# A change to a kernel

A Trainium2 kernel in Tile for eight cores. Each change is traced through the code before it is run; then its result is given, and at the end why.

## The inputs

From the reference program:

~~~python
D_MODEL = 1024
BATCH = 1
SEQ = 256
DEPTH = 1
CONV_DIM = D_MODEL
CONV_WIDTH = 31
GMLP_DIM = D_MODEL
GMLP_HEADS = 8
GMLP_HEAD_DIM = GMLP_DIM // GMLP_HEADS
CHUNK = 128
N_EXPERTS = 32
TOP_K = 4
D_EXPERT = D_MODEL
SWIGLU_ALPHA = 1.702
SWIGLU_LIMIT = 7.0
MOE_BLOCK = 256
LN_EPS = 1e-5
DEEPNORM_ALPHA = (2.0 * DEPTH) ** 0.25
DEEPNORM_BETA = (8.0 * DEPTH) ** -0.25
N_MOD = 6
IN_WIDTHS = (CONV_DIM, CONV_DIM, GMLP_DIM, GMLP_DIM, D_MODEL, D_MODEL)
IN_DIM = sum(IN_WIDTHS)
IN_SPLITS = tuple(int(s) for s in np.cumsum(IN_WIDTHS)[:-1])
kernel_name = "conformer_gmlp_moe_deepnorm_block"
_first_inputs = setup_float32
_narrow_inputs = setup_float32
~~~

The reference program's inputs, by name, type and shape, before any split over the cores:

~~~text
x: bfloat16 [1, 256, 1024]
c: bfloat16 [1, 1024]
w_ada: bfloat16 [1, 1024, 6144]
b_ada: bfloat16 [1, 6144]
w_in: bfloat16 [1, 1024, 6144]
b_in: bfloat16 [1, 6144]
conv_w: bfloat16 [1, 31, 1024]
conv_b: bfloat16 [1, 1024]
ln_a_g: bfloat16 [1, 1024]
ln_a_b: bfloat16 [1, 1024]
w_pa: bfloat16 [1, 1024, 1024]
b_pa: bfloat16 [1, 1024]
ln_v_g: bfloat16 [1, 1024]
ln_v_b: bfloat16 [1, 1024]
w_s: bfloat16 [1, 8, 128, 128]
b_s: bfloat16 [1, 8, 128]
w_pb: bfloat16 [1, 1024, 1024]
b_pb: bfloat16 [1, 1024]
w_out: bfloat16 [1, 1024, 1024]
b_out: bfloat16 [1, 1024]
post1_g: bfloat16 [1, 1024]
post1_b: bfloat16 [1, 1024]
w_router: bfloat16 [1, 1024, 32]
b_router: bfloat16 [1, 32]
w_up: bfloat16 [1, 32, 1024, 2048]
b_up: bfloat16 [1, 32, 2048]
w_down: bfloat16 [1, 32, 1024, 1024]
b_down: bfloat16 [1, 32, 1024]
post2_g: bfloat16 [1, 1024]
post2_b: bfloat16 [1, 1024]
~~~

## The kernel

This version passes the check below. Parts that the changes do not touch are left out, as marked.

~~~python
import numpy as np
import ml_dtypes
from concourse import bass, mybir
F32 = mybir.dt.float32
BF16 = mybir.dt.bfloat16
ACT = mybir.ActivationFunctionType
OP = mybir.AluOpType
AXX = mybir.AxisListType.X
EIGHT = ("core_a", "core_b", "hbm")
FOUR = ("core_a", "core_b")
ALPHA = 2.0 ** 0.25
EPS = 1e-5
LIMIT = 7.0
SW_ALPHA = 1.702
NPF = 2
NDY = 15
NBUF = 11
NS = NPF + NDY
KT = 8
CW = 31
def input_shard_spec():
    return {
        "c": (None, EIGHT),
        "w_ada": (None, EIGHT, None),
        "conv_w": (None, None, EIGHT),
        "conv_b": (None, EIGHT),
        "ln_a_g": (None, EIGHT),
        "ln_a_b": (None, EIGHT),
        "ln_v_g": (None, EIGHT),
        "ln_v_b": (None, EIGHT),
        "w_s": (None, EIGHT, None, None),
        "b_s": (None, EIGHT, None),
        "w_pa": (None, EIGHT, None),
        "w_pb": (None, EIGHT, None),
        "w_down": (None, None, FOUR, None),
    }
def _tables():
    i = np.arange(128)
    ident = np.eye(128)
    sel = np.zeros((128, 2, 32))
    for b in range(2):
        for p in range(128):
            sel[p, b, 2 * (p % 16) + b] = 1.0
    mask = (i[:, None] <= i[None, :]).astype(np.float64)
    rsel = np.zeros((128, 2, 128))
    for h in range(2):
        for m in range(128):
            rsel[2 * (m // 32) + h, h, m] = 1.0
    bf = np.concatenate([ident, sel.reshape(128, 64), mask, rsel.reshape(128, 256)], axis=1)
    blk = (i[:, None] % 32 == i[None, :] % 32) / 1024.0
    f32 = blk
    e = np.arange(32)
    par = np.zeros((2, 32, 100))
    free = (e >= 2 * NPF).astype(np.float64)
    for p in range(2):
        before = (e[:, None] < e[None, :]) if p == 0 else (e[:, None] > e[None, :])
        tri = free[:, None] * before
        wgt = np.where(e >= 2 * NPF, 1.0, np.where(e // NPF == p, -1.0, 1.0))
        par[p, :, 0:32] = 2 * tri - wgt[:, None]
        par[p, :, 32:64] = tri
        for i in range(NPF):
            par[p, p * NPF + i, 64 + i] = 1.0
        par[p, :, 72:72 + NDY] = np.arange(NDY)[None, :]
        par[p, :, 96] = e
        par[p, :, 97] = free
        par[p, :, 98] = p - 2
    return bf.astype(ml_dtypes.bfloat16), f32.astype(np.float32), par.astype(ml_dtypes.bfloat16)
def kernel(tc, ins, outs):
    nc = tc.nc
    V, S, T, G = nc.vector, nc.scalar, nc.tensor, nc.gpsimd
    tb_np, tf_np, tp_np = _tables()
    tab_b = nc.inline_tensor(tb_np, name="tab_b")
    tab_f = nc.inline_tensor(tf_np, name="tab_f")
# ... lines 74 to 77 left out
    tok = nc.sync.snap(pid * 32)
    par = nc.sync.snap(pid % 2)
    pre0 = nc.sync.snap((pid % 2) * NPF)
    from contextlib import ExitStack
    with ExitStack() as top:
        per = top.enter_context(tc.sbuf_pool(name="per", bufs=1))
        w1 = top.enter_context(tc.sbuf_pool(name="w1", bufs=NPF))
        mix = ExitStack()
        mix.enter_context(
            tc.manual_schedule(
                engines={
                    mybir.EngineType.PE,
                    mybir.EngineType.Pool,
                    mybir.EngineType.DVE,
                    mybir.EngineType.Activation,
                }
            )
        )
        mx = mix.enter_context(tc.sbuf_pool(name="mx", bufs=1))
        wk4 = mix.enter_context(tc.sbuf_pool(name="wk4", bufs=4))
        wk = mix.enter_context(tc.sbuf_pool(name="wk", bufs=2))
        ps = mix.enter_context(tc.psum_pool(name="ps", bufs=7))
        def P(pool, shape, dt, name):
            return pool.tile(shape, dt, name=name)
        def bank(shape, dt, name):
            return ps.tile(shape, dt, name=name, tag="bank")
        cB = P(per, [128, 576], BF16, "cB")
        cF = P(per, [128, 128], F32, "cF")
        ident = cB[:, 0:128]
        mask = cB[:, 192:320]
        blk = cF[:, 0:128]
        def selb(b):
            return cB[:, 128 + 32 * b : 160 + 32 * b]
        e1 = P(mx, [128, 8, 16], F32, "e1")
        e1b = P(mx, [128, 8, 32], F32, "e1b")
        e2 = P(mx, [128, 8, 8], F32, "e2")
        eg = P(mx, [128, 2, 256], BF16, "eg")
        e3a = P(mx, [128, 2, 1024], BF16, "e3a")
        e3b = P(mx, [128, 2, 1024], BF16, "e3b")
        e5 = P(per, [128, 8, 256], BF16, "e5")
        e6 = P(per, [32, 8, 32], BF16, "e6")
        e7 = P(per, [128, 2, 1024], BF16, "e7")
        e8 = P(per, [128, 8, 256], BF16, "e8")
        recvs = [e1, e1b, e2, eg, e3a, e3b, e5, e6, e7, e8]
        cc = top.enter_context(
            tc.collective(replica_groups=[list(range(8))], shared_outs=[t[:] for t in recvs], sems=10)
        )
        sem_of = {id(t): cc.sems[i] for i, t in enumerate(recvs)}
        def send(dst, src, **kw):
            sem = sem_of[id(dst)]
            n = cc.remote_dma_broadcast_einops(dst[:], src, remote_sem=sem, **kw)
            cc.wait_inc(sem, n, acquire=[dst[:]])
        chain = []
        def bulk(out, in_, depth=3, after=None):
            h = nc.sync.dma_start(out=out, in_=in_)
            if after is not None:
                tc.add_manual_dep(
                    h.ins,
                    after.ins.name,
                    mybir.DependencyInfo(mybir.DependencyClass.Sync, mybir.DependencyReason.DATA),
                )
            elif len(chain) >= depth:
                tc.add_manual_dep(
                    h.ins,
                    chain[-depth].ins.name,
                    mybir.DependencyInfo(mybir.DependencyClass.Sync, mybir.DependencyReason.DATA),
                )
            chain.append(h)
        ccol = P(mx, [128, 1], BF16, "ccol")
        nc.sync.dma_start(out=ccol[:], in_=ins["c"][:, :].rearrange("o d -> d o"))
        wada = P(mx, [128, 6144], BF16, "wada")
        wada_d = ins["w_ada"][0]
        xt = P(mx, [128, 2, 1024], BF16, "xt")
        xd = ins["x"][0]
        for b in range(2):
            nc.scalar.dma_start(out=xt[:, b], in_=xd[128 * b : 128 * b + 128, :])
        crows = P(mx, [31, 128], BF16, "crows")
        nc.scalar.dma_start(out=crows[:], in_=ins["conv_w"][0])
        nc.gpsimd.dma_start(out=cB[:], in_=tab_b[:, :])
        for h in range(2):
            nc.sync.dma_start(out=wada[:, 1024 * h : 1024 * h + 1024], in_=wada_d[:, 1024 * h : 1024 * h + 1024])
# ... lines 159 to 161 left out
        nc.gpsimd.dma_start(out=arows[56:64, :], in_=ins["b_pb"][0].rearrange("(a c) -> a c", a=8))
        onesb = P(mx, [128, 128], BF16, "onesb")
        V.memset(onesb[:], 1.0)
        mhalf = P(per, [128, 8], F32, "mhalf")
        V.memset(mhalf[:], -0.5)
        epsf = P(per, [1, 131], F32, "epsf")
        V.memset(epsf[:, 0:128], 1.0)
        V.memset(epsf[:, 128:131], 0.0)
        V.memset(epsf[:, 129:130], EPS)
        zpad = P(mx, [128, 286], BF16, "zpad")
        V.memset(zpad[:, 0:30], 0.0)
        warm = P(mx, [128, 8], F32, "warm")
        S.activation(warm[:], mhalf[:], ACT.Sigmoid)
        rhsw = P(mx, [128, 512], BF16, "rhsw")
        V.memset(rhsw[:], 0.0)
        wps = ps.tile([128, 512], F32, name="wps", tag="warm", bufs=1)
        def spin(n):
            for _ in range(n):
                T.matmul(wps[:], lhsT=rhsw[:, 0:128], rhs=rhsw[:], start=True, stop=True)
        spin(9)
        xbs = P(mx, [128, 2, 2, 6], F32, "xbs")
        xmv = P(mx, [128, 2, 2], F32, "xmv")
        xve = P(mx, [128, 2], F32, "xve")
        def xstat(b):
            for h in range(2):
                V.bn_stats(xbs[:, b, h], xt[:, b, 512 * h : 512 * h + 512])
        xstat(0)
        csg = P(mx, [128, 1], F32, "csg")
        S.activation(csg[:], ccol[:], ACT.Sigmoid)
        cs = P(mx, [128, 1], BF16, "cs")
        V.tensor_mul(cs[:], ccol[:], csg[:])
# ... lines 193 to 196 left out
        for i in range(16):
            T.matmul(mp[:, i : i + 1], lhsT=wada[:, 128 * i : 128 * i + 128], rhs=cs[:], start=True, stop=True)
        mpo = P(mx, [128, 16], F32, "mpo")
        mpo_i = S.copy(mpo[:], mp[:])
        send(e1, mpo[:], repeat="R p f -> S p R f")
        win = P(mx, [128, 6, KT, 128], BF16, "win")
        wind = ins["w_in"][0].rearrange("(k p) c -> p k c", p=128)
        b6 = ins["b_in"][0].rearrange("(s c) -> s c", s=6)
# ... lines 205 to 209 left out
        for s in (1, 0):
            bulk(win[:, s], wind[:, :, bass.ds(s * 1024 + col, 128)], after=mpo_i if s else None, depth=1)
        bulk(win[:, 3], wind[:, :, bass.ds(3 * 1024 + col, 128)])
        for s in (2, 4, 5):
# ... lines 214 to 292 left out
        for j in range(12, 24):
            V.tensor_scalar(diag[:, j], ident, cT[:, j : j + 1], None, OP.mult)
        def proj(s, name):
            o = bank([128, 256], F32, name)
            for i, k in enumerate((0, 2, 4, 6, 1, 3, 5, 7)):
                T.matmul(o[:], lhsT=win[:, s, k], rhs=hT[:, k], start=i == 0, stop=i == KT - 1)
            return o
        def tok_block(ap, b):
            return ap.rearrange("p (m w) -> p w m", w=2)[:, b]
        pg = proj(1, "pg")
        sg = wk4.tile([128, 256], F32, name="sg", tag="t")
# ... lines 304 to 316 left out
        ev = wk4.tile([128, 2, 128], F32, name="ev", tag="t")
        S.activation(ev[:], vp[:], ACT.Erf, scale=0.5 ** 0.5)
        vh2 = wk4.tile([128, 2, 128], F32, name="vh2", tag="t")
# ... lines 320 to 336 left out
        for b in range(2):
            junk = wk.tile([128, 128], F32, name="junk%d" % b, tag="junk")
            S.activation(junk[:], g2[:, b], ACT.Square, scale=1.0 / 32, accum_out=st[:, 6 + b : 7 + b])
        zc = P(mx, [128, 2, 128], F32, "zc")
        for b in range(2):
            V.tensor_scalar(zc[:, b], zp[b][:], 1.0 / 1024, 0.0, OP.mult, OP.add, accum_out=st[:, b : b + 1])
            junk = wk.tile([128, 128], F32, name="junkc%d" % b, tag="junk")
            S.activation(junk[:], zp[b][:], ACT.Square, scale=1.0 / 32, accum_out=st[:, 2 + b : 3 + b])
        send(e2, st[:], repeat="R p f -> S p R f")
        up = proj(2, "up")
        gp = bank([128, 2, 256], F32, "gp")
        for b in range(2):
            for k in range(KT):
                T.matmul(gp[:, b], lhsT=tok_block(hT[:, k], b), rhs=win[:, 4:6, k], start=k == 0, stop=False)
            T.matmul(gp[:, b], lhsT=onesb[0:1, :], rhs=brow[:, 4:6], start=False, stop=True)
        ub = wk4.tile([128, 256], F32, name="ub", tag="t")
        V.tensor_scalar(ub[:], up[:], bin_[2], None, OP.add)
        eu = wk4.tile([128, 256], F32, name="eu", tag="t")
        S.activation(eu[:], ub[:], ACT.Erf, scale=0.5 ** 0.5)
        rT_ps = bank([128, 4], BF16, "rT_ps")
        T.transpose(rT_ps[:], rows[:], ident[0:4, 0:4])
        rT = P(mx, [128, 4], F32, "rT")
        S.copy(rT[:], rT_ps[:])
        lag, lab, lvg, lvb = [rT[:, i : i + 1] for i in range(4)]
        wc_ps = bank([128, 128], BF16, "wc_ps")
        T.transpose(wc_ps[:], ws[:], ident)
        sgo = P(mx, [128, 2, 256], BF16, "sgo")
        S.activation(sgo[:], gp[:], ACT.Sigmoid)
        tot = P(mx, [128, 8], F32, "tot")
        tot_i = V.tensor_reduce(tot[:], e2[:].rearrange("p r f -> p f r"), AXX, OP.add)
        for k in range(2, KT):
            bulk(wout[:, k], ins["w_out"][0][128 * k : 128 * k + 128, :], after=tot_i if k == 2 else None)
        bup = P(mx, [32, 2, 256], BF16, "bup")
        for h in range(2):
            nc.sync.dma_start(out=bup[:, h], in_=ins["b_up"][0][:, bass.ds(h * 1024 + qcol, 256)])
        tpar = P(mx, [32, 100], BF16, "tpar")
        nc.sync.dma_start(out=tpar[:], in_=tab_p[bass.ds(par, 1)].rearrange("o e c -> (o e) c"))
        tv = tot[:].rearrange("p (w q b) -> p w q b", w=2, q=2)
        m2 = P(mx, [128, 2, 2], F32, "m2")
        V.tensor_mul(m2[:], tv[:, :, 0], tv[:, :, 0])
        vr = P(mx, [128, 2, 2], F32, "vr")
        V.scalar_tensor_tensor(vr[:], tv[:, :, 1], EPS, m2[:], OP.add, OP.subtract)
        u2 = P(mx, [128, 256], F32, "u2")
        V.scalar_tensor_tensor(u2[:], eu[:], 1.0, ub[:], OP.add, OP.mult)
        wcT = P(mx, [128, 128], BF16, "wcT")
        V.tensor_mul(wcT[:], wc_ps[:], mask)
        rs_ps = bank([128, 128], F32, "rs_ps")
        T.matmul(rs_ps[:], lhsT=onesb[:], rhs=wcT[:], start=True, stop=True)
        bs_ps = bank([128, 128], F32, "bs_ps")
        T.matmul(bs_ps[:], lhsT=onesb[0:1, :], rhs=bsrow[:], start=True, stop=True)
        bs_sb = P(mx, [128, 128], F32, "bs_sb")
        S.activation(bs_sb[:], bs_ps[:], ACT.Copy, scale=0.5)
        lvh = P(mx, [128, 2], F32, "lvh")
        V.tensor_scalar(lvh[:], rT[:, 2:4], 0.5, None, OP.mult)
        Bt = P(mx, [128, 128], F32, "Bt")
        V.scalar_tensor_tensor(Bt[:], rs_ps[:], lvh[:, 1:2], bs_sb[:], OP.mult, OP.add)
        rstd = P(mx, [128, 2, 2], F32, "rstd")
        nmr = P(mx, [128, 2, 2], F32, "nmr")
# ... lines 395 to 401 left out
        V.scalar_tensor_tensor(nmr[:, 0], tv[:, 0, 0], -1.0, rstd[:, 0], OP.mult, OP.mult)
        def evac(i, dst, src):
            if i % 2:
                S.copy(dst, src)
            else:
                V.tensor_copy(dst, src)
        def reduce_cols(rcv, name):
            o = bank([128, KT, 32], F32, name)
            for k in range(KT):
                for b in range(2):
                    T.matmul(
                        o[:, k],
                        lhsT=rcv[:, b, 128 * k : 128 * k + 128],
                        rhs=selb(b),
                        start=b == 0,
                        stop=b == 1,
                    )
            return o
# ... lines 420 to 427 left out
        zs = wk4.tile([128, 256], F32, name="zs", tag="t")
        S.activation(zs[:], zt[0][:].rearrange("p b t -> p (b t)"), ACT.Sigmoid, bias=lab, scale=lag)
        V.scalar_tensor_tensor(nmr[:, 1], tv[:, 1, 0], -1.0, rstd[:, 1], OP.mult, OP.mult)
        zl_ = wk4.tile([128, 256], F32, name="zl_", tag="t")
# ... lines 432 to 443 left out
        for g in range(2):
# ... lines 445 to 452 left out
            sgT.append(t)
        def colb(c):
            return aT[:, c : c + 8].unsqueeze(2).broadcast_to([128, 8, 32])
        mc = P(mx, [128, KT, 32], F32, "mc")
# ... lines 457 to 459 left out
        G.tensor_add(mc[:], mc[:], mc2[:])
        def partial_out(src, w, name, engs):
            yp = P(mx, [128, 2, 1024], BF16, name)
            outs_ = []
            for b in range(2):
                for n in range(2):
                    o = bank([128, 512], F32, name + "%d%d" % (b, n))
                    T.matmul(o[:], lhsT=tok_block(src, b), rhs=w[:, 512 * n : 512 * n + 512], start=True, stop=True)
                    outs_.append((engs[2 * b + n], yp[:, b, 512 * n : 512 * n + 512], o[:]))
            return yp, outs_
# ... lines 470 to 475 left out
        mt = wk4.tile([128, 2, 128], F32, name="mt", tag="t")
# ... lines 477 to 522 left out
        def load_static(i, after=None):
            wu = w1.tile([128, KT, 512], BF16, name="wu%d" % i, tag="wu")
            wd = w1.tile([128, 2, 1024], BF16, name="wd%d" % i, tag="wd")
# ... lines 526 to 543 left out
        yb = reduce_cols(e3a, "yb")
# ... lines 545 to 550 left out
        for k in range(KT):
            for j in range(4):
# ... lines 553 to 558 left out
                )
        def reduce_tokens(dst, rcv):
            for j in range(4):
                for b in range(2):
                    T.matmul(
                        dst[32 * j : 32 * j + 32, :],
                        lhsT=selb(b),
                        rhs=rcv[:, b, 256 * j : 256 * j + 256],
                        start=b == 0,
                        stop=b == 1,
                    )
        def ln_stats(pool, pspool, src, acc, name, tag=None):
            sq = wk4.tile([128, 256], F32, name=name + "sq", tag="t") if pool is mx else P(pool, [128, 256], F32, name + "sq")
            o = pspool.tile([128, 3], F32, name=name + "ps", tag=tag)
            T.matmul(o[:], lhsT=epsf[0:1, 0:128], rhs=epsf[0:1, 128:131], start=True, stop=False)
            S.activation(sq[:], src, ACT.Square, accum_out=acc[:, 1:2])
            V.tensor_scalar(acc[:, 2:3], acc[:, 0:1], -1.0, None, OP.mult)
            T.matmul(o[:], lhsT=blk, rhs=acc[:], start=False, stop=True)
            m = P(pool, [128, 1], F32, name + "m")
            V.tensor_scalar(m[:], o[:, 0:1], o[:, 2:3], o[:, 1:2], OP.mult, OP.add)
            r = P(pool, [128, 1], F32, name + "r")
            G.tensor_tensor(r[:], m[:], mhalf[:, 0:1], OP.pow)
            return o[:, 0:1], r[:]
# ... lines 582 to 585 left out
        mu, rs = ln_stats(mx, ps, r1[:], a1, "l1", "bank")
        r1g = P(mx, [128, 256], F32, "r1g")
        V.scalar_tensor_tensor(r1g[:], r1[:], mu, p1g, OP.subtract, OP.mult)
        x1 = P(per, [128, 256], F32, "x1")
        a2 = P(mx, [128, 3], F32, "a2")
        V.scalar_tensor_tensor(x1[:], r1g[:], rs, p1b, OP.mult, OP.add, accum_out=a2[:, 0:1])
        mu, rs = ln_stats(mx, ps, x1[:], a2, "l2", "bank")
        hh = wk4.tile([128, 256], F32, name="hh", tag="t")
        V.scalar_tensor_tensor(hh[:], x1[:], mu, scale2, OP.subtract, OP.mult)
        h2 = P(mx, [128, 256], BF16, "h2")
        V.scalar_tensor_tensor(h2[:], hh[:], rs, shift2, OP.mult, OP.add)
        h2p = bank([128, 2, 128], BF16, "h2p")
        for h in range(2):
            T.transpose(h2p[:, h], h2[:, 128 * h : 128 * h + 128], ident)
        h2o = P(mx, [128, 256], BF16, "h2o")
        V.tensor_copy(
            h2o[:].rearrange("p (j h t) -> p h j t", j=4, h=2), h2p[:].rearrange("p h (j t) -> p h j t", j=4)
        )
        send(e5, h2o[:], repeat="R p f -> S p R f")
        spin(1)
        lgp = bank([32, 32], F32, "lgp")
        for k in range(KT):
            T.matmul(lgp[:], lhsT=h2o[:, 32 * k : 32 * k + 32], rhs=wrt[:, k], start=k == 0, stop=False)
        T.matmul(lgp[:], lhsT=onesb[0:1, 0:32], rhs=brt[:], start=False, stop=True)
        lg = P(mx, [32, 32], F32, "lg")
        V.tensor_copy(lg[:], lgp[:])
        m8 = P(mx, [32, 8], F32, "m8")
        V.max(m8[:], lg[:])
        nm = P(mx, [32, 1], F32, "nm")
        V.tensor_scalar(nm[:], m8[:, 0:1], -1.0, None, OP.mult)
        ex = P(mx, [32, 32], F32, "ex")
        S.activation(ex[:], lg[:], ACT.Exp, bias=nm[:])
        exm = P(mx, [32, 32], F32, "exm")
        sm = P(mx, [32, 2], F32, "sm")
        V.scalar_tensor_tensor(exm[:], lg[:], m8[:, 3:4], ex[:], OP.is_ge, OP.mult, accum_out=sm[:, 0:1])
        V.reciprocal(sm[:, 1:2], sm[:, 0:1])
        spin(4)
        gt = P(mx, [32, 32], BF16, "gt")
        V.tensor_scalar(gt[:], exm[:], sm[:, 1:2], None, OP.mult)
        send(e6, gt[:], repeat="R t e -> S t R e")
        tpf = P(mx, [32, 100], F32, "tpf")
        S.copy(tpf[:], tpar[:])
        bq = P(per, [32, 1024], BF16, "bq")
        S.activation(bq[:], bdn[:], ACT.Copy, scale=0.125)
        sel = P(per, [32, NS], BF16, "sel")
        V.tensor_copy(sel[:, 0:NPF], tpar[:, 64 : 64 + NPF])
        S.activation(warm[:], mhalf[:], ACT.Sigmoid)
        gtp = bank([32, 256], BF16, "gtp")
        for r in range(8):
            T.transpose(gtp[:, 32 * r : 32 * r + 32], e6[:, r], ident[0:32, 0:32])
        amax = P(mx, [32, 1], F32, "amax")
        V.tensor_reduce(amax[:], gtp[:], AXX, OP.max)
        ab = P(mx, [32, 1], BF16, "ab")
        V.tensor_scalar(ab[:], amax[:], 0.0, None, OP.is_gt)
        gT = P(per, [32, 256], BF16, "gT")
        V.tensor_copy(gT[:], gtp[:])
        anf = P(mx, [32, 2], F32, "anf")
        V.tensor_mul(anf[:, 0:1], ab[:], tpf[:, 97:98])
        qr = bank([32, 2], F32, "qr")
        T.matmul(qr[:, 0:1], lhsT=tpar[:, 0:32], rhs=ab[:], start=True, stop=True)
        T.matmul(qr[:, 1:2], lhsT=tpar[:, 32:64], rhs=ab[:], start=True, stop=True)
        V.tensor_scalar(anf[:, 1:2], qr[:, 0:1], tpf[:, 98:99], anf[:, 0:1], OP.is_le, OP.mult)
        V.tensor_scalar(sel[:, NPF:NS], tpf[:, 72 : 72 + NDY], qr[:, 1:2], anf[:, 1:2], OP.is_equal, OP.mult)
        vb = P(mx, [32, 1], BF16, "vb")
        V.tensor_copy(vb[:], anf[:, 1:2])
        rowp = bank([1, NS + NPF + 1], F32, "rowp")
        T.matmul(rowp[:, 0:NS], lhsT=tpar[:, 96:97], rhs=sel[:], start=True, stop=True)
        T.matmul(rowp[:, NS : NS + NPF], lhsT=ab[:], rhs=sel[:, 0:NPF], start=True, stop=True)
        T.matmul(rowp[:, NS + NPF : NS + NPF + 1], lhsT=vb[:], rhs=onesb[0:32, 0:1], start=True, stop=True)
        rowi = P(per, [1, NS + NPF + 1], mybir.dt.int32, "rowi")
        V.tensor_copy(rowi[:], rowp[:])
        bsp = bank([128, 4, NS], F32, "bsp")
        for c in range(4):
            T.matmul(bsp[:, c], lhsT=bup[:, c // 2, 128 * (c % 2) : 128 * (c % 2) + 128], rhs=sel[:], start=True, stop=True)
        bsl = P(per, [128, 4, NS], F32, "bsl")
        S.copy(bsl[:, 0:2], bsp[:, 0:2])
        S.activation(bsl[:, 2:4], bsp[:, 2:4], ACT.Copy, bias=1.0)
        spin(4)
        mix.close()
        w2 = top.enter_context(tc.sbuf_pool(name="w2", bufs=NBUF, reuse_waits="tile"))
        yps = top.enter_context(tc.psum_pool(name="yps", bufs=1, reuse_waits="tile"))
        zps = top.enter_context(tc.psum_pool(name="zps", bufs=4, reuse_waits="tile"))
        ek = top.enter_context(tc.sbuf_pool(name="ek", bufs=2, reuse_waits="tile"))
        def dyn_tiles(i):
            return (
                w2.tile([128, KT, 512], BF16, name="xu%d" % i, tag="wu"),
                w2.tile([128, 2, 1024], BF16, name="xd%d" % i, tag="wd"),
            )
        def dyn_load(i, wu, wd):
            e = nc.values_load(rowi[0:1, NPF + i : NPF + i + 1], engines=[ET.SP], min_val=0, max_val=31, skip_runtime_bounds_check_because="an expert index times a one-hot column")
            src = wud[bass.ds(e, 1)].rearrange("o (k p) c -> p (o k) c", p=128)
            for h in range(2):
                nc.sync.dma_start(out=wu[:, :, 256 * h : 256 * h + 256], in_=src[:, :, bass.ds(h * 1024 + qcol, 256)])
            nc.sync.dma_start(out=wd[:], in_=wdd[bass.ds(e, 1)].rearrange("o (h p) c -> p (o h) c", p=128))
        ET = mybir.EngineType
        dyn = [dyn_tiles(i) for i in range(NBUF)]
        ya_ps = [[yps.tile([128, 512], F32, name="y%d%d" % (b, n)) for n in range(2)] for b in range(2)]
        for b in range(2):
            for n in range(2):
                T.matmul(
                    ya_ps[b][n][:],
                    lhsT=tok_block(gT[:], b),
                    rhs=bq[:, 512 * n : 512 * n + 512],
                    start=True,
                    stop=False,
                    skip_group_check=True,
                )
        def expert(slot, wu, wd):
            gs = zps.tile([128, 256], F32, name="gs%d" % slot, tag="z")
            T.matmul(gs[:], lhsT=sel[:, slot : slot + 1].broadcast_to([32, 128]), rhs=gT[:], start=True, stop=True)
            gb = ek.tile([128, 256], BF16, name="gb%d" % slot, tag="gb")
            S.copy(gb[:], gs[:])
            acts = []
            for hb in range(2):
                z = []
                for half in range(2):
                    t = zps.tile([128, 256], F32, name="z%d_%d%d" % (slot, hb, half), tag="z")
                    for k in range(KT):
                        T.matmul(
                            t[:],
                            lhsT=wu[:, k, 256 * half + 128 * hb : 256 * half + 128 * hb + 128],
                            rhs=e5[:, :, 32 * k : 32 * k + 32],
                            start=k == 0,
                            stop=k == KT - 1,
                        )
                    z.append(t)
                def ek_tile(n):
                    return ek.tile([128, 256], BF16, name="%s%d_%d" % (n, slot, hb), tag=n)
                g, l, sg_, w_, a_ = [ek_tile(n) for n in ("g", "l", "sg", "w", "a")]
                V.tensor_scalar(g[:], z[0][:], bsl[:, hb, slot : slot + 1], LIMIT, OP.add, OP.min)
                S.activation(sg_[:], g[:], ACT.Sigmoid, scale=SW_ALPHA)
                V.tensor_mul(w_[:], g[:], gb[:])
                S.activation(l[:], z[1][:], ACT.Identity, bias=bsl[:, 2 + hb, slot : slot + 1])
                V.tensor_mul(w_[:], w_[:], sg_[:])
                V.tensor_scalar(l[:], l[:], 1.0 - LIMIT, 1.0 + LIMIT, OP.max, OP.min)
                V.tensor_mul(a_[:], w_[:], l[:])
                acts.append(a_)
            for hb in range(2):
                for b in range(2):
                    for n in range(2):
                        T.matmul(
                            ya_ps[b][n][:],
                            lhsT=tok_block(acts[hb][:], b),
                            rhs=wd[:, hb, 512 * n : 512 * n + 512],
                            start=False,
                            stop=False,
                            skip_group_check=True,
                        )
        comp = [ET.PE, ET.Activation, ET.DVE]
        ndyn = nc.values_load(rowi[0:1, NS + NPF : NS + NPF + 1], engines=comp + [ET.SP], min_val=0, max_val=NDY, skip_runtime_bounds_check_because="at most 15 experts are left for a half after balancing")
        dyn_load(0, *dyn[0])
        with ExitStack() as st_:
            for i in range(1, NBUF):
                st_.enter_context(tc.If(ndyn > i))
                dyn_load(i, *dyn[i])
        flags = [
            nc.values_load(rowi[0:1, NS + i : NS + i + 1], engines=comp, min_val=0, max_val=1, skip_runtime_bounds_check_because="the sum of a one-hot column times a 0/1 flag")
            for i in range(NPF)
        ]
        for i in range(NPF):
            with tc.If(flags[i] > 0):
                expert(i, *wts[i])
        with ExitStack() as st_:
            for i in range(NDY):
                st_.enter_context(tc.If(ndyn > i, label="slot%d" % i, preferred_fallthrough_block=True))
                if i + 1 < NDY:
                    tc.mark_branch_hint_location("slot%d" % (i + 1), hint=ndyn > i + 1, engines=comp)
                if i >= NBUF:
                    dyn.append(dyn[i - NBUF])
                    dyn_load(i, *dyn[i])
                expert(NPF + i, *dyn[i])
        yo = P(ek, [128, 2, 1024], BF16, "yo")
        for b in range(2):
            for n in range(2):
                evac(n, yo[:, b, 512 * n : 512 * n + 512], ya_ps[b][n][:])
        send(e7, yo[:], rearrange="R (S p) b f -> S (R p) b f")
        G.tensor_scalar(x1[:], x1[:], ALPHA, None, OP.mult)
        fr = zps.tile([128, 256], F32, name="fr", tag="z")
        reduce_tokens(fr, e7)
        r2 = P(ek, [128, 256], F32, "r2")
        a3 = P(ek, [128, 3], F32, "a3")
        V.tensor_mul(r2[:], fr[:], gate2)
        V.scalar_tensor_tensor(r2[:], r2[:], 1.0, x1[:], OP.mult, OP.add, accum_out=a3[:, 0:1])
        mu, rs = ln_stats(ek, zps, r2[:], a3, "l3", "z")
        r2g = P(ek, [128, 256], F32, "r2g")
        V.scalar_tensor_tensor(r2g[:], r2[:], mu, p2g, OP.subtract, OP.mult)
        ob = P(ek, [128, 256], BF16, "ob")
        V.scalar_tensor_tensor(ob[:], r2g[:], rs, p2b, OP.mult, OP.add)
        send(e8, ob[:], repeat="R p f -> S p R f")
        od = outs[0][0].rearrange("(r t) f -> t r f", t=32)
        for j in range(4):
            eng = nc.sync if j % 2 else nc.scalar
            eng.dma_start(out=od[:, :, 256 * j : 256 * j + 256], in_=e8[32 * j : 32 * j + 32])
~~~

## The check

Each version is built for the chip and then run in the instruction-level simulator with its race detector on. The run must end, and the outputs must be finite and agree with the reference within bounds. A version can fail by a data race, a semaphore race, a deadlock, NaN or inf, wrong values, a read of memory that it has not written, or a refusal by the build. The simulator fills memory that was never written with NaN and refuses most reads of bytes that still belong to an earlier tile. Tile gives a tile its slot at its first write; tiles of one tag take their slots in the order in which the code first writes them, while other ready work may be reordered; a deadlock over slots is found when the kernel is built. The race detector takes semaphore waits and drains, with what follows from them, as order. Queue order serves between TensorE's matmuls and transposes, except in the row-tile case below; on another engine it does not order a compute instruction's write after an earlier compute instruction's read, whatever the distance. It also counts as data races, when nothing orders them, two engines on one PSUM bank and 32-partition quadrant, reads included; two matmuls from different row tiles of one tiling mode into one bank and quadrant; and two Pool instructions in which different Q7 cores both read or both write the same 16 partitions, the cores being counted from each operand's start partition. A wait on an engine's compute instruction covers its earlier compute instructions. Most reads of SBUF or PSUM bytes last written under another tensor's name are refused, padding included.

## Change 1, to the kernel above

~~~diff
--- before.py
+++ after.py
@@ -13,9 +13,14 @@
 LIMIT = 7.0
 SW_ALPHA = 1.702
 NPF = 2
-NDY = 15
-NBUF = 11
-NS = NPF + NDY
+CAP = 64
+NDN = 8
+NSM = 15
+NBD = 4
+NBS = 7
+SD = NPF
+SS = NPF + NDN
+NS = NPF + NDN + NSM
 KT = 8
 CW = 31
 def input_shard_spec():
@@ -46,11 +51,12 @@
     for h in range(2):
         for m in range(128):
             rsel[2 * (m // 32) + h, h, m] = 1.0
-    bf = np.concatenate([ident, sel.reshape(128, 64), mask, rsel.reshape(128, 256)], axis=1)
+    iot = np.tile(np.arange(1, CAP + 1), 2)[None, :].repeat(128, 0)
+    bf = np.concatenate([ident, sel.reshape(128, 64), mask, rsel.reshape(128, 256), iot], axis=1)
     blk = (i[:, None] % 32 == i[None, :] % 32) / 1024.0
     f32 = blk
     e = np.arange(32)
-    par = np.zeros((2, 32, 100))
+    par = np.zeros((2, 32, 104))
     free = (e >= 2 * NPF).astype(np.float64)
     for p in range(2):
         before = (e[:, None] < e[None, :]) if p == 0 else (e[:, None] > e[None, :])
@@ -60,10 +66,12 @@
         par[p, :, 32:64] = tri
         for i in range(NPF):
             par[p, p * NPF + i, 64 + i] = 1.0
-        par[p, :, 72:72 + NDY] = np.arange(NDY)[None, :]
+        par[p, :, 72:72 + NSM] = np.arange(NSM)[None, :]
         par[p, :, 96] = e
         par[p, :, 97] = free
         par[p, :, 98] = p - 2
+        par[p, :, 99] = -1 - p
+        par[p, :, 100] = np.where(free > 0, CAP, 1024)
     return bf.astype(ml_dtypes.bfloat16), f32.astype(np.float32), par.astype(ml_dtypes.bfloat16)
 def kernel(tc, ins, outs):
     nc = tc.nc
@@ -101,11 +109,12 @@
             return pool.tile(shape, dt, name=name)
         def bank(shape, dt, name):
             return ps.tile(shape, dt, name=name, tag="bank")
-        cB = P(per, [128, 576], BF16, "cB")
+        cB = P(per, [128, 704], BF16, "cB")
         cF = P(per, [128, 128], F32, "cF")
         ident = cB[:, 0:128]
         mask = cB[:, 192:320]
         blk = cF[:, 0:128]
+        iot = cB[:, 576:704]
         def selb(b):
             return cB[:, 128 + 32 * b : 160 + 32 * b]
         e1 = P(mx, [128, 8, 16], F32, "e1")
@@ -170,6 +179,8 @@
         V.memset(epsf[:, 129:130], EPS)
         zpad = P(mx, [128, 286], BF16, "zpad")
         V.memset(zpad[:, 0:30], 0.0)
+        ones32 = P(mx, [32, 256], F32, "ones32")
+        V.memset(ones32[:], 1.0)
         warm = P(mx, [128, 8], F32, "warm")
         S.activation(warm[:], mhalf[:], ACT.Sigmoid)
         rhsw = P(mx, [128, 512], BF16, "rhsw")
@@ -369,7 +380,7 @@
         bup = P(mx, [32, 2, 256], BF16, "bup")
         for h in range(2):
             nc.sync.dma_start(out=bup[:, h], in_=ins["b_up"][0][:, bass.ds(h * 1024 + qcol, 256)])
-        tpar = P(mx, [32, 100], BF16, "tpar")
+        tpar = P(mx, [32, 104], BF16, "tpar")
         nc.sync.dma_start(out=tpar[:], in_=tab_p[bass.ds(par, 1)].rearrange("o e c -> (o e) c"))
         tv = tot[:].rearrange("p (w q b) -> p w q b", w=2, q=2)
         m2 = P(mx, [128, 2, 2], F32, "m2")
@@ -623,36 +634,52 @@
         gt = P(mx, [32, 32], BF16, "gt")
         V.tensor_scalar(gt[:], exm[:], sm[:, 1:2], None, OP.mult)
         send(e6, gt[:], repeat="R t e -> S t R e")
-        tpf = P(mx, [32, 100], F32, "tpf")
+        tpf = P(mx, [32, 104], F32, "tpf")
         S.copy(tpf[:], tpar[:])
         bq = P(per, [32, 1024], BF16, "bq")
         S.activation(bq[:], bdn[:], ACT.Copy, scale=0.125)
         sel = P(per, [32, NS], BF16, "sel")
         V.tensor_copy(sel[:, 0:NPF], tpar[:, 64 : 64 + NPF])
         S.activation(warm[:], mhalf[:], ACT.Sigmoid)
+        e5c = P(per, [128, KT, 256], BF16, "e5c")
+        for h, eng in enumerate((V, G)):
+            eng.tensor_copy(
+                e5c[:, 4 * h : 4 * h + 4].rearrange("p k (r t) -> p k r t", r=8),
+                e5[:, :, 128 * h : 128 * h + 128].rearrange("p r (k t) -> p k r t", k=4),
+            )
         gtp = bank([32, 256], BF16, "gtp")
         for r in range(8):
             T.transpose(gtp[:, 32 * r : 32 * r + 32], e6[:, r], ident[0:32, 0:32])
-        amax = P(mx, [32, 1], F32, "amax")
-        V.tensor_reduce(amax[:], gtp[:], AXX, OP.max)
+        used = P(mx, [32, 256], F32, "used")
+        cnt = P(mx, [32, 1], F32, "cnt")
+        V.scalar_tensor_tensor(used[:], gtp[:], 0.0, ones32[:], OP.is_gt, OP.mult, accum_out=cnt[:])
+        abf = P(mx, [32, 1], F32, "abf")
+        V.tensor_scalar(abf[:], cnt[:], 0.0, None, OP.is_gt)
+        cl = P(mx, [32, 2], BF16, "cl")
+        V.tensor_scalar(cl[:, 0:1], cnt[:], tpf[:, 100:101], abf[:], OP.is_gt, OP.mult)
+        V.tensor_scalar(cl[:, 1:2], cnt[:], tpf[:, 100:101], abf[:], OP.is_le, OP.mult)
+        gT = P(per, [32, 256], BF16, "gT")
+        S.copy(gT[:], gtp[:])
+        qr = bank([32, 4], F32, "qr")
+        T.matmul(qr[:, 0:2], lhsT=tpar[:, 0:32], rhs=cl[:], start=True, stop=True)
+        T.matmul(qr[:, 2:4], lhsT=tpar[:, 32:64], rhs=cl[:], start=True, stop=True)
+        clf = P(mx, [32, 2], F32, "clf")
+        V.tensor_scalar(clf[:], cl[:], tpf[:, 97:98], None, OP.mult)
+        own = P(mx, [32, 2], F32, "own")
+        for i in range(2):
+            V.tensor_scalar(own[:, i : i + 1], qr[:, i : i + 1], tpf[:, 98 + i : 99 + i], clf[:, i : i + 1], OP.is_le, OP.mult)
+        for i, (s0, n) in enumerate(((SD, NDN), (SS, NSM))):
+            V.tensor_scalar(sel[:, s0 : s0 + n], tpf[:, 72 : 72 + n], qr[:, 2 + i : 3 + i], own[:, i : i + 1], OP.is_equal, OP.mult)
         ab = P(mx, [32, 1], BF16, "ab")
-        V.tensor_scalar(ab[:], amax[:], 0.0, None, OP.is_gt)
-        gT = P(per, [32, 256], BF16, "gT")
-        V.tensor_copy(gT[:], gtp[:])
-        anf = P(mx, [32, 2], F32, "anf")
-        V.tensor_mul(anf[:, 0:1], ab[:], tpf[:, 97:98])
-        qr = bank([32, 2], F32, "qr")
-        T.matmul(qr[:, 0:1], lhsT=tpar[:, 0:32], rhs=ab[:], start=True, stop=True)
-        T.matmul(qr[:, 1:2], lhsT=tpar[:, 32:64], rhs=ab[:], start=True, stop=True)
-        V.tensor_scalar(anf[:, 1:2], qr[:, 0:1], tpf[:, 98:99], anf[:, 0:1], OP.is_le, OP.mult)
-        V.tensor_scalar(sel[:, NPF:NS], tpf[:, 72 : 72 + NDY], qr[:, 1:2], anf[:, 1:2], OP.is_equal, OP.mult)
-        vb = P(mx, [32, 1], BF16, "vb")
-        V.tensor_copy(vb[:], anf[:, 1:2])
-        rowp = bank([1, NS + NPF + 1], F32, "rowp")
+        V.tensor_copy(ab[:], abf[:])
+        ownb = P(mx, [32, 2], BF16, "ownb")
+        V.tensor_copy(ownb[:], own[:])
+        NR = NS + NPF + 2
+        rowp = bank([1, NR], F32, "rowp")
         T.matmul(rowp[:, 0:NS], lhsT=tpar[:, 96:97], rhs=sel[:], start=True, stop=True)
         T.matmul(rowp[:, NS : NS + NPF], lhsT=ab[:], rhs=sel[:, 0:NPF], start=True, stop=True)
-        T.matmul(rowp[:, NS + NPF : NS + NPF + 1], lhsT=vb[:], rhs=onesb[0:32, 0:1], start=True, stop=True)
-        rowi = P(per, [1, NS + NPF + 1], mybir.dt.int32, "rowi")
+        T.matmul(rowp[:, NS + NPF : NR], lhsT=onesb[0:32, 0:1], rhs=ownb[:], start=True, stop=True)
+        rowi = P(per, [1, NR], mybir.dt.int32, "rowi")
         V.tensor_copy(rowi[:], rowp[:])
         bsp = bank([128, 4, NS], F32, "bsp")
         for c in range(4):
@@ -660,25 +687,43 @@
         bsl = P(per, [128, 4, NS], F32, "bsl")
         S.copy(bsl[:, 0:2], bsp[:, 0:2])
         S.activation(bsl[:, 2:4], bsp[:, 2:4], ACT.Copy, bias=1.0)
-        spin(4)
+        h2t = P(per, [128, 2, 1024], BF16, "h2t")
+        for b in range(2):
+            o = bank([128, KT, 128], BF16, "h2t_ps%d" % b)
+            for k in range(KT):
+                T.transpose(o[:, k], tok_block(e5c[:, k], b), ident)
+            evac(b, h2t[:, b], o[:].rearrange("p k c -> p (k c)"))
+        cum = P(mx, [32, 256], F32, "cum")
+        V.tensor_tensor_scan(cum[:], ones32[:], used[:], 0.0, OP.mult, OP.add)
+        posT = P(mx, [32, 256], BF16, "posT")
+        V.tensor_mul(posT[:], cum[:], used[:])
+        psp = bank([128, 2, 2, NSM], F32, "psp")
+        for b in range(2):
+            T.matmul(psp[:, 0, b], lhsT=tok_block(posT[:], b), rhs=sel[:, SS:NS], start=True, stop=True)
+            T.matmul(psp[:, 1, b], lhsT=tok_block(gT[:], b), rhs=sel[:, SS:NS], start=True, stop=True)
+        pos = P(per, [128, 2, NSM], F32, "pos")
+        V.tensor_copy(pos[:], psp[:, 0])
+        gsel = P(per, [128, 2, NSM], BF16, "gsel")
+        V.tensor_copy(gsel[:], psp[:, 1])
         mix.close()
-        w2 = top.enter_context(tc.sbuf_pool(name="w2", bufs=NBUF, reuse_waits="tile"))
+        w2 = top.enter_context(tc.sbuf_pool(name="w2", bufs=1, reuse_waits="tile"))
         yps = top.enter_context(tc.psum_pool(name="yps", bufs=1, reuse_waits="tile"))
         zps = top.enter_context(tc.psum_pool(name="zps", bufs=4, reuse_waits="tile"))
         ek = top.enter_context(tc.sbuf_pool(name="ek", bufs=2, reuse_waits="tile"))
         def dyn_tiles(i):
             return (
-                w2.tile([128, KT, 512], BF16, name="xu%d" % i, tag="wu"),
-                w2.tile([128, 2, 1024], BF16, name="xd%d" % i, tag="wd"),
+                w2.tile([128, KT, 512], BF16, name="xu" + i),
+                w2.tile([128, 2, 1024], BF16, name="xd" + i),
             )
-        def dyn_load(i, wu, wd):
-            e = nc.values_load(rowi[0:1, NPF + i : NPF + i + 1], engines=[ET.SP], min_val=0, max_val=31, skip_runtime_bounds_check_because="an expert index times a one-hot column")
+        def dyn_load(slot, wu, wd):
+            e = nc.values_load(rowi[0:1, slot : slot + 1], engines=[ET.SP], min_val=0, max_val=31, skip_runtime_bounds_check_because="an expert index times a one-hot column")
             src = wud[bass.ds(e, 1)].rearrange("o (k p) c -> p (o k) c", p=128)
             for h in range(2):
                 nc.sync.dma_start(out=wu[:, :, 256 * h : 256 * h + 256], in_=src[:, :, bass.ds(h * 1024 + qcol, 256)])
             nc.sync.dma_start(out=wd[:], in_=wdd[bass.ds(e, 1)].rearrange("o (h p) c -> p (o h) c", p=128))
         ET = mybir.EngineType
-        dyn = [dyn_tiles(i) for i in range(NBUF)]
+        dens = [dyn_tiles("d%d" % i) for i in range(NBD)]
+        smal = [dyn_tiles("s%d" % i) for i in range(NBS)]
         ya_ps = [[yps.tile([128, 512], F32, name="y%d%d" % (b, n)) for n in range(2)] for b in range(2)]
         for b in range(2):
             for n in range(2):
@@ -704,7 +749,7 @@
                         T.matmul(
                             t[:],
                             lhsT=wu[:, k, 256 * half + 128 * hb : 256 * half + 128 * hb + 128],
-                            rhs=e5[:, :, 32 * k : 32 * k + 32],
+                            rhs=e5c[:, k],
                             start=k == 0,
                             stop=k == KT - 1,
                         )
@@ -731,29 +776,117 @@
                             stop=False,
                             skip_group_check=True,
                         )
+        def gather(j):
+            pick = ek.tile([128, 2, 2 * CAP], BF16, name="pick%d" % j, tag="pick")
+            for b in range(2):
+                V.tensor_scalar(pick[:, b], iot, pos[:, b, j : j + 1], None, OP.is_equal)
+            xp = zps.tile([128, KT, CAP], F32, name="xp%d" % j, tag="z")
+            for k in range(KT):
+                for b in range(2):
+                    T.matmul(
+                        xp[:, k],
+                        lhsT=h2t[:, b, 128 * k : 128 * k + 128],
+                        rhs=pick[:, b, 0:CAP],
+                        start=b == 0,
+                        stop=b == 1,
+                    )
+            xg = ek.tile([128, KT, CAP], BF16, name="xg%d" % j, tag="xg")
+            V.tensor_copy(xg[:, 0:4], xp[:, 0:4])
+            S.copy(xg[:, 4:8], xp[:, 4:8])
+            pp = zps.tile([128, 2, 128], BF16, name="pp%d" % j, tag="z")
+            gp_ = zps.tile([128, 1], F32, name="gp_%d" % j, tag="z")
+            for b in range(2):
+                T.transpose(pp[:, b], pick[:, b], ident)
+            for b in range(2):
+                T.matmul(gp_[:], lhsT=pick[:, b], rhs=gsel[:, b, j : j + 1], start=b == 0, stop=b == 1)
+            put = ek.tile([128, 2, 128], BF16, name="put%d" % j, tag="put")
+            S.copy(put[:], pp[:])
+            gw = ek.tile([128, 1], F32, name="gw%d" % j, tag="gw")
+            V.tensor_copy(gw[:], gp_[:])
+            return xg, put, gw
+        def small(j, wu, wd, ready):
+            xg, put, gw = ready
+            slot = SS + j
+            z = []
+            for half in range(2):
+                t = zps.tile([128, 2, CAP], F32, name="zs%d_%d" % (j, half), tag="z")
+                for hb in range(2):
+                    for k in range(KT):
+                        T.matmul(
+                            t[:, hb],
+                            lhsT=wu[:, k, 256 * half + 128 * hb : 256 * half + 128 * hb + 128],
+                            rhs=xg[:, k],
+                            start=k == 0,
+                            stop=k == KT - 1,
+                        )
+                z.append(t)
+            g, l, sg_, a_ = [ek.tile([128, 2, CAP], BF16, name="s%s%d" % (n, j), tag="s" + n) for n in ("g", "l", "sg", "a")]
+            for hb in range(2):
+                V.tensor_scalar(g[:, hb], z[0][:, hb], bsl[:, hb, slot : slot + 1], LIMIT, OP.add, OP.min)
+            S.activation(sg_[:], g[:], ACT.Sigmoid, scale=SW_ALPHA)
+            for hb in range(2):
+                S.activation(l[:, hb], z[1][:, hb], ACT.Identity, bias=bsl[:, 2 + hb, slot : slot + 1])
+            V.tensor_mul(g[:], g[:], sg_[:])
+            V.tensor_scalar(l[:], l[:], 1.0 - LIMIT, 1.0 + LIMIT, OP.max, OP.min)
+            V.tensor_mul(a_[:], g[:], l[:])
+            nxt = gather(j + 1) if j + 1 < NSM else None
+            yx = zps.tile([128, 512], F32, name="yx%d" % j, tag="z")
+            for hb in range(2):
+                for n in range(2):
+                    T.matmul(
+                        yx[CAP * n : CAP * n + CAP],
+                        lhsT=a_[:, hb],
+                        rhs=wd[:, hb, 512 * n : 512 * n + 512],
+                        start=hb == 0,
+                        stop=hb == 1,
+                    )
+            yb_ = ek.tile([128, 512], BF16, name="yb%d" % j, tag="yb")
+            V.tensor_scalar(yb_[:, 0:256], yx[:, 0:256], gw[:], None, OP.mult)
+            S.activation(yb_[:, 256:512], yx[:, 256:512], ACT.Copy, scale=gw[:])
+            for b in range(2):
+                for n in range(2):
+                    T.matmul(
+                        ya_ps[b][n][:],
+                        lhsT=put[CAP * n : CAP * n + CAP, b],
+                        rhs=yb_[CAP * n : CAP * n + CAP],
+                        start=False,
+                        stop=False,
+                        skip_group_check=True,
+                    )
+            return nxt
         comp = [ET.PE, ET.Activation, ET.DVE]
-        ndyn = nc.values_load(rowi[0:1, NS + NPF : NS + NPF + 1], engines=comp + [ET.SP], min_val=0, max_val=NDY, skip_runtime_bounds_check_because="at most 15 experts are left for a half after balancing")
-        dyn_load(0, *dyn[0])
-        with ExitStack() as st_:
-            for i in range(1, NBUF):
-                st_.enter_context(tc.If(ndyn > i))
-                dyn_load(i, *dyn[i])
+        why = "at most 15 experts are left for a half after balancing"
+        def count(i, hi, engines):
+            return nc.values_load(rowi[0:1, NS + NPF + i : NS + NPF + i + 1], engines=engines, min_val=0, max_val=hi, skip_runtime_bounds_check_because=why)
+        for i, (hi, tiles, s0) in enumerate(((NDN, dens, SD), (NSM, smal, SS))):
+            n_sp = count(i, hi, [ET.SP])
+            with ExitStack() as st_:
+                for j, t in enumerate(tiles):
+                    st_.enter_context(tc.If(n_sp > j))
+                    dyn_load(s0 + j, *t)
         flags = [
             nc.values_load(rowi[0:1, NS + i : NS + i + 1], engines=comp, min_val=0, max_val=1, skip_runtime_bounds_check_because="the sum of a one-hot column times a 0/1 flag")
             for i in range(NPF)
         ]
+        nd, ns = count(0, NDN, comp + [ET.SP]), count(1, NSM, comp + [ET.SP])
         for i in range(NPF):
             with tc.If(flags[i] > 0):
                 expert(i, *wts[i])
+        ready = gather(0)
         with ExitStack() as st_:
-            for i in range(NDY):
-                st_.enter_context(tc.If(ndyn > i, label="slot%d" % i, preferred_fallthrough_block=True))
-                if i + 1 < NDY:
-                    tc.mark_branch_hint_location("slot%d" % (i + 1), hint=ndyn > i + 1, engines=comp)
-                if i >= NBUF:
-                    dyn.append(dyn[i - NBUF])
-                    dyn_load(i, *dyn[i])
-                expert(NPF + i, *dyn[i])
+            for i in range(NDN):
+                st_.enter_context(tc.If(nd > i, preferred_fallthrough_block=True))
+                if i >= NBD:
+                    dens.append(dens[i - NBD])
+                    dyn_load(SD + i, *dens[i])
+                expert(SD + i, *dens[i])
+        with ExitStack() as st_:
+            for j in range(NSM):
+                st_.enter_context(tc.If(ns > j, preferred_fallthrough_block=True))
+                if j >= NBS:
+                    smal.append(smal[j - NBS])
+                    dyn_load(SS + j, *smal[j])
+                ready = small(j, *smal[j], ready)
         yo = P(ek, [128, 2, 1024], BF16, "yo")
         for b in range(2):
             for n in range(2):
~~~

### Trace

1. Hunks in order.
   - Constants: `NDY`/`NBUF` go; `CAP=64`, `NDN=8`, `NSM=15`, `NBD=4`, `NBS=7`, `NS=25`.
   - Tables: `iot` adds 128 columns to `cB`; `par` has 104 columns, with new 99 and 100.
   - `ones32` is added to `mx`.
   - Router tail: `e5c` (V and G), `used`, `cnt`, `cl`, `qr` [32,4], `own`, `sel`, `ownb`, and `rowp`/`rowi` of 29 columns.
   - `spin(4)` is removed; `h2t`, `cum`, `posT`, `psp`, `pos`, `gsel` are added.
   - `w2` has `bufs=1` and eleven named tile pairs.
   - `expert` reads `e5c[:, k]`.
   - `gather` and `small` are new, with `ek` tags pick, xg, put, gw, sg, sl, ssg, sa, yb and `zps` tag z.
   - Loads and Ifs are split into dense and small.

2. Table and ownership. Does the split between halves cover each expert once? Dense: p=0 owns where 2·before − W ≤ −2, which gives floor(W/2); p=1 uses ≤ −1, giving ceil(W/2). Small uses column 99: −1 for p=0 and −2 for p=1, so ceil and floor. Dense needs more than 64 of 1024 assignments, so at most 15 experts and 8 per half. Small has at most 28 free experts plus 2 statics on the other half, so 15. Both bounds equal `NDN` and `NSM`. Statics get 1024 in column 100, so they always count as small, and `tpf[:, 97:98]` removes them from `own`. Closed.

3. `e5c`. Old rhs `e5[:, :, 32 * k : 32 * k + 32]` ran r, then t. The copy puts `p k r t` from columns `(k t)`, so `e5c[:, k]` holds 256 tokens in the same order. V writes k 0–3 and G writes 4–7; both operands are SBUF, so Pool is legal. Later readers are `h2t` and `expert`, after both writers under Tile's dependencies.

4. Positions. `tensor_tensor_scan(cum, ones32, used, 0.0, mult, add)` gives the running count over 256 tokens. `posT` is bf16 with integers up to 256, exact. `psp` takes four matmuls with `start=True, stop=True`; each clears only the bits of the bank and none adds to an earlier one, so the data stays. `pos` of 0 matches no entry of `iot` (1 to 64). A slot with a zero `sel` column yields zero `pos` and an empty `pick`. Correct.

5. `gather(0)`: `pick` [128,2,128]; `xp` is 8×64×4 = 2048 bytes, one bank; the closed groups per k lie in disjoint columns. `V.tensor_copy(xg[:, 0:4], xp[:, 0:4])` and `S.copy(xg[:, 4:8], ...)` read one bank from two engines. Does anything order them? Tile serialises same-bank pairs of different engines within one tensor, so the collision that the Trainium skill describes on its PSUM page is not met. The same closes `yx`.

6. `small`, j=0, 7, 14. `yx[CAP * n : ...]` puts n=0 in quadrants 0–1 and n=1 in quadrants 2–3. The start flag for n=1 therefore leaves the bits of n=0 alone. The last matmuls use `put[CAP * n : CAP * n + CAP, b]`, K=64, from row tiles 0 and 64. Do two row tiles share a bank? Row tile 0 goes only to `ya_ps[b][0]` and row tile 64 only to `ya_ps[b][1]`: different tiles, different banks. At j=14 `nxt` is None. Closed.

7. `zps` has four slots. In j=0 the order is z0, z1, xp, pp, gp_, yx. gp_ reuses the slot of z0, whose V reads precede it in code; yx reuses that of z1, whose S reads do. No tile waits on a later one. PSUM total is 4 + 4 banks.

8. Tag clash: `"s" + "g"` equals the expert's tag "sg". Shapes [128,256] and [128,2,64] share two slots sized to the larger. Releases follow code order, so this is harmless. xg, put and gw of trip j live beside those of j+1 in two slots. Fine.

9. Loads. `n_sp` guards SP only; `nd` and `ns` repeat the values on comp and SP. Dense slot 4 reuses `dens[0]` after expert 0; small slot 7 reuses `smal[0]`. The initial loads of either kind write the tiles under the same conditions as the readers. Closed.

10. Space after `mix.close()`. `w1`, `w2`, `per` and `ek` are alive together. `w2` did not shrink: 4+7 = 11 pairs × 12288 = 135168 bytes, as with `NBUF` 11. `w1`: 2 × 12288 = 24576.

11. Visible `per` tiles, rounded to 32 bytes: cB 1408, cF 512, e5 4096, e6 512, e7 4096, e8 4096, mhalf 32, epsf 544, x1 1024, bq 2048, sel 64, e5c 4096, gT 512, rowi 128, bsl 416, h2t 4096, pos 128, gsel 64. Sum 27872.

12. `ek`, two slots per tag: gb, g, l, sg, w, a 6144; pick 1024, xg 2048, put 1024, gw 64, sl/ssg/sa 1536, yb 2048, together 7744; yo 8192, r2 2048, a3 64, r2g 2048, ob 1024, l3sq 2048, l3m and l3r 128, together 15552. Sum 29440.

13. Total 135168 + 24576 + 27872 + 29440 = 217056 bytes per partition. The Trainium skill, on its SBUF page, gives about 208 KiB usable on trn2 after the descriptor scratch, 212992 bytes. The total is 4064 above. Does the passing code contradict this count? Without the additions (7744 in `ek`, 8192 for `e5c` and `h2t`, 256 for `cB`, 352 small) it comes to 200512, which leaves 12480. That fits, and a twelfth pair of 12288 would barely have fitted before any unseen tile.

14. Unseen tiles only add. `gate2`, `p2g` and `p2b` are read after `mix.close()`, so their bytes must lie in a pool that survives it; their definitions are left out. If single-use tags in `ek` took one slot rather than two, about 7776 bytes would come off, giving 209280 with those three still to add. That would be near the limit, so the overflow is firm only with two slots per tag, as the pool's rule states.

15. Weighing. The arithmetic of routing, the PSUM banks, the row tiles and the slot order all closed. The remaining finding is space: some 16.5 KB was added beside an unchanged eleven-pair weight buffer that had about 12 KB of room before counting unseen tiles. That would be met at build, before any run. The forecast is a refusal for lack of SBUF space, with doubt over how the pool sizes single-use tags.

Verdict before the run: the build refuses it (chance of passing: 32 in 100).

### Result

The version was refused by the build.

~~~text
ValueError: Not enough space for pool "ek" with 28.75 kb per partition, max_allocated=0 in MemoryType.SB. There was 15.625 kb per partition left
Pool allocated at kernel.py:794
~~~

## Trying a fix

Step 13 found this fault. The message's pool "ek" of 28.75 kb is step 12's 29440 bytes; 15.625 kb was left, so 13440 bytes are missing. One small weight pair returns 12288, and `e5`, unread after `mix.close()`, returns 4096 by moving to `mx`.

~~~diff
--- before.py
+++ after.py
@@ -18,5 +18,5 @@
 NSM = 15
 NBD = 4
-NBS = 7
+NBS = 6
 SD = NPF
 SS = NPF + NDN
@@ -124,5 +124,5 @@
         e3a = P(mx, [128, 2, 1024], BF16, "e3a")
         e3b = P(mx, [128, 2, 1024], BF16, "e3b")
-        e5 = P(per, [128, 8, 256], BF16, "e5")
+        e5 = P(mx, [128, 8, 256], BF16, "e5")
         e6 = P(per, [32, 8, 32], BF16, "e6")
         e7 = P(per, [128, 2, 1024], BF16, "e7")
~~~

The two edits free 16384 bytes against 13440 missing, leaving 2944. While `mx` lives, the total stays the same. Small slots 6 and 12 now reuse the first pair, as the printed indexing allows. `e5` joins `e1` and `e3a`, receive tiles already in `mx`; both copies into `e5c` precede reuse. The gather and small paths have never been run, so a hidden second fault is the main risk. Chance of passing: 66 in 100.

The patched version deadlocked.

~~~text
concourse.bass_interp.DeadlockException: Deadlock detected!
Tile xg2_2107 (needed by I-2040, BassTileConditionalBlock from kernel.py::883) is waiting for a slot of tag 'xg' of pool 'ek' (bufs=2); all of that tag's slots are held by xg0_1327, xg1_2015.
If the tiles on a line above must be live at the same time, raise bufs= for their tag or give some of them another tag.
Core 0, ins I-3799, BassTileRelease from test.py::541 deadlocked waiting for instruction I-2055, InstMatmult from kernel.py::815 to complete in instruction I-3799
Core 0, ins I-3799, BassTileRelease from test.py::541 deadlocked waiting for instruction I-2052, InstMatmult from kernel.py::815 to complete in instruction I-3799
Core 0, ins I-3799, BassTileRelease from concourse/ke
~~~

### A second try, on top of the first

The run shows the space fault is gone; a second one that it hid now shows. Pool 'ek' has two slots of tag 'xg', held by xg0 and xg1, and xg2 waits. xg0 is created by `gather(0)` outside the Ifs but read in `small(0)` inside, so its release waits for the whole outer block. xg1 is created in block 0 and read in block 1, nested in it, so it is held too. `gather(2)`, inside block 1, needs a third slot before either block can end. The change's `nxt = gather(j + 1)` set this off; `put` and `gw` have the same slip. A repair can carry values into nested blocks without new tiles. Two sets created once and rewritten alternately do so, as `smal` already does, and keep the early gather. The message's last line is cut.

~~~diff
--- before.py
+++ after.py
@@ -777,5 +777,13 @@
                             skip_group_check=True,
                         )
+        def carry_tiles(i):
+            return (
+                ek.tile([128, KT, CAP], BF16, name="xg%d" % i, tag="xg"),
+                ek.tile([128, 2, 128], BF16, name="put%d" % i, tag="put"),
+                ek.tile([128, 1], F32, name="gw%d" % i, tag="gw"),
+            )
+        carry = [carry_tiles(i) for i in range(2)]
         def gather(j):
+            xg, put, gw = carry[j % 2]
             pick = ek.tile([128, 2, 2 * CAP], BF16, name="pick%d" % j, tag="pick")
             for b in range(2):
@@ -791,5 +799,4 @@
                         stop=b == 1,
                     )
-            xg = ek.tile([128, KT, CAP], BF16, name="xg%d" % j, tag="xg")
             V.tensor_copy(xg[:, 0:4], xp[:, 0:4])
             S.copy(xg[:, 4:8], xp[:, 4:8])
@@ -800,7 +807,5 @@
             for b in range(2):
                 T.matmul(gp_[:], lhsT=pick[:, b], rhs=gsel[:, b, j : j + 1], start=b == 0, stop=b == 1)
-            put = ek.tile([128, 2, 128], BF16, name="put%d" % j, tag="put")
             S.copy(put[:], pp[:])
-            gw = ek.tile([128, 1], F32, name="gw%d" % j, tag="gw")
             V.tensor_copy(gw[:], gp_[:])
             return xg, put, gw
~~~

Each of the three tags now has exactly two tiles for its two slots, so none can wait for a slot, and the space total is unchanged. Trip j reads set j % 2 while the next gather rewrites the other set, last read in trip j-1; Tile orders that rewrite. All other `ek` and `zps` tiles of a trip are created and last read in one block. The risk left is values or a race in paths never run yet. Chance of passing: 72 in 100.

The patched version passed the check.

The last run confirms on the simulator, not on a chip, that both faults are cured: `ek` fits and the carried tiles no longer wait for slots. Neither space edit is proven alone, but by the sums both are needed. The price is one of the seven small weight pairs loaded ahead; the early gather stays. `e6`, also unread after `mix.close()`, could move to `mx` for 512 bytes more room.

## Why change 1 failed

Space: in this pool of two buffers each tag takes two slots, single-use tags included. `bufs=2` in the code states it and the refusal bears it out. Before the change `ek` came to 21696 bytes against 24800 left, so it fitted.

Slots: a tile takes its slot at its first write and is released after its last access, here its last reader. If the first write is outside a nested block and that reader sits inside it, the release comes only after that whole block, with everything nested deeper. A chain that hands a new tile to each deeper block therefore needs a slot more at each level. The deadlock message shows this, as the waiting release depends on a matmul inside the conditional block. Before the change the kernel was safe because `expert` creates and last reads its `ek` tiles within one block, and the weight tiles passed between levels are fixed ones, created outside and rewritten.

On a chip. The build refuses this version, so no program exists and nothing reaches a chip.

The trace in hindsight. The forecast of a refusal was right, and steps 10 to 13 decided it; step 12's sum is the pool's exact size. Step 14 is false in "the overflow is firm only with two slots per tag": at one slot for the single-use tags `ek` is 21664 bytes, still above the 16000 left. Step 13's 4064 counts printed tiles only; against its 212992 limit, 9376 further bytes were taken, making 13440.

Step 8 is false in "xg, put and gw of trip j live beside those of j+1 in two slots. Fine." That takes releases to follow code order, which nested Ifs break; the first try's run shows it. The space refusal had hidden this fault, and the patched version passed once both were mended.

To carry over. When a change adds tiles to pools that live together with a large weight buffer, add up every live pool in bytes with each tag times `bufs`, single-use tags included, and compare the growth with the room the passing kernel had. Where a tile is first written outside a conditional block, at the top level or in an enclosing block, and read inside it, count its slot as held until that inner block ends, with everything nested in it.
